# A change to a kernel

A Trainium2 kernel in Tile for eight cores. Each change is traced through the code before it is run; then its result is given, and at the end why.

## The inputs

From the reference program:

~~~python
D_MODEL = 1024
BATCH = 1
SEQ = 1024
DEPTH = 1
NSA_HEADS = 8
NSA_KV_GROUPS = 2
NSA_GROUP = NSA_HEADS // NSA_KV_GROUPS
NSA_HEAD_DIM = 64
ROPE_DIM = NSA_HEAD_DIM // 4
ROPE_THETA = 500000.0
CMP_BLOCK = 32
CMP_STRIDE = 16
CMP_HIDDEN = 256
SLC_BLOCK = 64
SLC_TOPK = 16
WINDOW = 512
Q_BLOCK = 128
RET_HEADS = 4
RET_QK_DIM = 128
RET_V_DIM = 256
RET_CHUNK = 128
RET_ROPE_THETA = 10000.0
D_FF = 2816
CONV_WIDTH = 3
EPS = 1e-6
NEG = -1e30
NSA_Q_W = NSA_HEADS * NSA_HEAD_DIM
NSA_KV_W = NSA_KV_GROUPS * NSA_HEAD_DIM
RET_QK_W = RET_HEADS * RET_QK_DIM
RET_V_W = RET_HEADS * RET_V_DIM
IN_SPLITS = (NSA_Q_W, 6 * NSA_KV_W, 3 * NSA_HEADS, RET_QK_W, RET_QK_W, RET_V_W, RET_V_W, 2 * D_MODEL)
IN_PROJ_W = sum(IN_SPLITS)
kernel_name = 'hybrid_nsa_retention_convffn'
_drawn_inputs = setup_float32
def setup_float32(seed: int = 0) -> dict:
    key = jax.random.key(0)
    ks = jax.random.split(key, 20)
    f32 = jnp.float32
    L = DEPTH
    def nrm(k, shape, fan_in):
        return jax.random.normal(k, shape, f32) * (fan_in ** -0.5)
    def gain(k, shape):
        return 1.0 + 0.02 * jax.random.normal(k, shape, f32)
    return {
        'x': jax.random.normal(ks[0], (BATCH, SEQ, D_MODEL), f32),
        'norm_mix_w': gain(ks[1], (L, D_MODEL)),
        'w_in': nrm(ks[2], (L, D_MODEL, IN_PROJ_W), D_MODEL),
        'cmp_pe_k': 0.02 * jax.random.normal(ks[3], (L, CMP_BLOCK, NSA_HEAD_DIM), f32),
        'cmp_w1_k': nrm(ks[4], (L, CMP_BLOCK * NSA_HEAD_DIM, CMP_HIDDEN), CMP_BLOCK * NSA_HEAD_DIM),
        'cmp_w2_k': nrm(ks[5], (L, CMP_HIDDEN, NSA_HEAD_DIM), CMP_HIDDEN),
        'cmp_pe_v': 0.02 * jax.random.normal(ks[6], (L, CMP_BLOCK, NSA_HEAD_DIM), f32),
        'cmp_w1_v': nrm(ks[7], (L, CMP_BLOCK * NSA_HEAD_DIM, CMP_HIDDEN), CMP_BLOCK * NSA_HEAD_DIM),
        'cmp_w2_v': nrm(ks[8], (L, CMP_HIDDEN, NSA_HEAD_DIM), CMP_HIDDEN),
        'w_nsa_branch': nrm(ks[9], (L, NSA_Q_W, D_MODEL), NSA_Q_W),
        'ret_gn_w': gain(ks[10], (L, RET_HEADS, RET_V_DIM)),
        'w_ret_branch': nrm(ks[11], (L, RET_V_W, D_MODEL), RET_V_W),
        'w_mix_out': nrm(ks[12], (L, D_MODEL, D_MODEL), D_MODEL),
        'norm_ffn_w': gain(ks[13], (L, D_MODEL)),
        'w_ffn_up': nrm(ks[14], (L, D_MODEL, 2 * D_FF), D_MODEL),
        'ffn_conv_w': nrm(ks[15], (L, CONV_WIDTH, 2 * D_FF), CONV_WIDTH),
        'ffn_conv_b': 0.01 * jax.random.normal(ks[16], (L, 2 * D_FF), f32),
        'w_ffn_down': nrm(ks[17], (L, D_FF, D_MODEL), D_FF),
        'norm_final_w': gain(ks[18], (D_MODEL,)),
    }
def setup_float32(seed=0):
    import zlib
    import numpy as np
    out = dict(_drawn_inputs(seed))
    spreads = {}
    factors = {'norm_mix_w': 3.577,
     'cmp_pe_k': 64.0,
     'cmp_pe_v': 64.0,
     'ret_gn_w': 8.0,
     'norm_ffn_w': 11.746,
     'ffn_conv_b': 24.031,
     'norm_final_w': 8.435}
    for name, (base, spread) in spreads.items():
        noise = np.random.default_rng([zlib.crc32(name.encode()), seed]).standard_normal(out[name].shape)
        drawn = base * np.exp(spread * noise) if base else spread * noise
        out[name] = jnp.asarray(drawn.astype(out[name].dtype))
    for name, factor in factors.items():
        out[name] = (out[name] * factor).astype(out[name].dtype)
    return out
def setup_inputs():
    return {k: jnp.asarray(v).astype(jnp.bfloat16) for k, v in setup_float32(0).items()}
~~~

## The kernel

This version passes the check below.

~~~python
import numpy as np
import ml_dtypes
from contextlib import ExitStack
import concourse.bass as bass
import concourse.tile as tile
from concourse import mybir
BF = mybir.dt.bfloat16
F32 = mybir.dt.float32
ACT = mybir.ActivationFunctionType
ALU = mybir.AluOpType
AX = mybir.AxisListType
NPBF = ml_dtypes.bfloat16
S = 1024
EPS = 1e-6
NEG = -1e30
FF = 352
GROUPS = [list(range(8))]
def input_shard_spec():
    q = ("core_b", "hbm")
    return {
        "cmp_w1_k": (None, None, q),
        "cmp_w1_v": (None, None, q),
        "cmp_w2_k": (None, q, None),
        "cmp_w2_v": (None, q, None),
    }
def _rope(dim, theta):
    half = dim // 2
    inv = np.power(np.float32(theta), -np.arange(half, dtype=np.float32) / half)
    ang = np.arange(S, dtype=np.float32)[:, None] * inv[None, :].astype(np.float32)
    return np.cos(ang).astype(np.float64), np.sin(ang).astype(np.float64)
def _tables():
    ident = np.eye(128)
    p = np.arange(128)
    diag = np.where(p[None, :] > p[:, None], NEG, 0.0)
    far = np.where(p[None, :] <= p[:, None], NEG, 0.0)
    swap_r = np.zeros((128, 128))
    for d in range(64):
        swap_r[d + 64, d] = -1.0
        swap_r[d, d + 64] = 1.0
    causal01 = (p[None, :] >= p[:, None]).astype(np.float64)
    t = np.arange(S)
    c = np.arange(128)
    cmp_ok = (16 * c[None, :] + 31 <= t[:, None]) & (c[None, :] < 63)
    cmp_bias = np.where(cmp_ok, 0.0, NEG)
    cmp_tc = cmp_bias[:, 0:64].reshape(8, 128, 64).transpose(1, 0, 2).reshape(128, 512)
    masks = np.concatenate([diag, diag.T, far, far.T, swap_r, causal01, cmp_tc], axis=1)
    cn, sn = _rope(16, 500000.0)
    rope_n = np.concatenate([cn, cn, -sn, sn], axis=1).reshape(8, 128, 32).transpose(1, 0, 2)
    cr, sr = _rope(128, 10000.0)
    cr = np.concatenate([cr.T, cr.T], 0)
    sr = np.concatenate([sr.T, sr.T], 0)
    ret = np.zeros((4, 4, 128, S))
    for h in range(4):
        lg = np.log1p(-np.exp2(-5.0 - h))
        qd = np.exp(lg * t)[None, :]
        kd = np.exp(-lg * t)[None, :] * (128.0 ** -0.5)
        ret[h, 0], ret[h, 1] = cr * qd, sr * qd
        ret[h, 2], ret[h, 3] = cr * kd, sr * kd
    pick = np.zeros((3, 64, S))
    for b in range(3):
        pick[b, b] = 1.0
    valid0 = (p >= 31).astype(np.float32)[:, None]
    return dict(
        ident=ident.astype(NPBF), masks=masks.astype(NPBF), cmp_ct=cmp_bias.T.astype(NPBF).copy(),
        rope_n=rope_n.astype(np.float32).copy(), ret=ret.reshape(4, 4 * 128, S).astype(NPBF),
        valid0=valid0, pick=pick.astype(NPBF),
    )
def kernel(tc, ins, outs):
    nc = tc.nc
    T = {k: nc.inline_tensor(v, name="tab_" + k) for k, v in _tables().items()}
    x = ins["x"][0]
    w_in = ins["w_in"][0].rearrange("(k p) c -> p k c", p=128)
    out = outs[0][0]
    pid = nc.sync.snap(nc.sync.partition_id())
    grp = nc.sync.snap(pid // 4)
    rh = nc.sync.snap(pid // 2)
    vpid = nc.vector.snap(nc.vector.partition_id())
    vg4 = nc.vector.snap((vpid // 4) * 4)
    vg = nc.vector.snap(vpid // 4)
    vp2 = nc.vector.snap((vpid // 2) * 2)
    mm = nc.tensor.matmul
    V, A, PE = nc.vector, nc.scalar, nc.tensor
    D = nc.sync.dma_start
    DA = nc.scalar.dma_start
    K = tc.keep_in_program_order
    def KD(**k):
        return K(D(**k))
    def KA(**k):
        return K(DA(**k))
    es = ExitStack()
    with tc.manual_schedule(engines={mybir.EngineType.PE}), es:
        W = es.enter_context(tc.sbuf_pool(name="W", bufs=1))
        psA = es.enter_context(tc.psum_pool(name="psA", bufs=4))
        psB = es.enter_context(tc.psum_pool(name="psB", bufs=1))
        psC = es.enter_context(tc.psum_pool(name="psC", bufs=2))
        psD = es.enter_context(tc.psum_pool(name="psD", bufs=1))
        def bank(shape=(128, 512), dt=F32):
            return psA.tile(list(shape), dt, name="bank", tag="bank")
        def fbank(shape=(128, 512), dt=F32):
            return psB.tile(list(shape), dt, name="fbank", tag="fbank")
        def cbank(shape=(128, 512), dt=F32):
            return psC.tile(list(shape), dt, name="cbank", tag="cbank")
        def dbank(shape=(128, 512), dt=F32):
            return psD.tile(list(shape), dt, name="dbank", tag="dbank")
        def exchange(dst, src, pat, how):
            with tc.collective(replica_groups=GROUPS, shared_outs=[dst], sems=1) as cc:
                (recv,) = cc.sems
                inc = cc.remote_dma_broadcast_einops(dst, src, remote_sem=recv, **{how: pat})
                cc.wait_inc(recv, inc, acquire=[dst])
        def allgather(dst, src):
            exchange(dst, src, "R p f -> S p R f", "repeat")
        def gather(pairs):
            with tc.collective(replica_groups=GROUPS, shared_outs=[d for d, _ in pairs], sems=len(pairs)) as cc:
                incs = [cc.remote_dma_broadcast_einops(d, s_, remote_sem=sem, repeat="R p f -> S p R f") for (d, s_), sem in zip(pairs, cc.sems)]
                for (d, _), sem, inc in zip(pairs, cc.sems, incs):
                    cc.wait_inc(sem, inc, acquire=[d])
        def wt(shape, name, dt=BF, pool=None, **k):
            return (pool or W).tile(list(shape), dt, name=name, **k)
        ident = wt([128, 128], "ident")
        msk = wt([128, 6 * 128 + 512], "msk")
        m_diag, m_diagT, m_far, m_farT, swap_r, causal01 = (msk[:, z * 128:(z + 1) * 128] for z in range(6))
        cmp_tc = msk[:, 768:1280].rearrange("p (i c) -> p i c", c=64)
        wret = wt([128, 8, 1024], "wret", tag="wret")
        wnsa = wt([128, 4, 1024], "wnsa")
        wmix = wt([128, 8, 1024], "wmix")
        orT = wt([128, 8, 128], "orT")
        hTa = wt([128, 8, 4, 128], "hTa", tag="bigA")
        hTb = wt([128, 8, 4, 128], "hTb", tag="bigB")
        xT = wt([128, 8, 128], "xT")
        ones_bf = wt([128, 128], "ones_bf")
        cvec = wt([8, FF], "cvec")
        nvec = wt([8, 128], "nvec")
        cvT = wt([128, 3, 8], "cvT", F32)
        wnf = wt([128, 8], "wnf", F32)
        V.memset(ones_bf[:], 1.0)
        cneg = wt([128, 8], "cneg", F32)
        V.memset(cneg[:], -0.5)
        epsb = wt([128, 1], "epsb", F32)
        V.memset(epsb[:], EPS)
        early, half = ExitStack(), ExitStack()
        S1 = half.enter_context(tc.sbuf_pool(name="S1", bufs=1))
        X = half.enter_context(tc.sbuf_pool(name="X", bufs=3))
        E = early.enter_context(tc.sbuf_pool(name="E", bufs=1))
        xt = wt([128, 1024], "xt", pool=E)
        wnm = wt([128, 1024], "wnm", pool=E)
        wkv = wt([128, 8, 768], "wkv", pool=E)
        wq3 = wt([128, 8, 196], "wq3", pool=E)
        tabq = wt([128, 8, 32], "tabq", F32, pool=E)
        tabk = wt([128, 1, 32], "tabk", F32, pool=E)
        wqr = wt([128, 8, 128], "wqr", pool=E)
        wkr = wt([128, 8, 128], "wkr", pool=E)
        tabr = wt([128, 4, S], "tabr", pool=E)
        wgr = wt([128, 8, 128], "wgr", pool=S1)
        wgm = wt([128, 8, 256], "wgm", pool=S1)
        w1 = wt([128, 32, 128], "w1", pool=S1)
        w2 = wt([128, 128], "w2", pool=S1)
        pe2 = wt([32, 128], "pe2", pool=S1)
        peT = wt([128, 32], "peT", pool=S1)
        gnwb = wt([128, 128], "gnwb", pool=S1)
        valid0 = wt([128, 1], "valid0", F32, pool=S1)
        cmp_ct = wt([128, S], "cmp_ct", pool=S1)
        def wslice(dst, off, n):
            KD(out=dst, in_=w_in[:, :, bass.ds(off, n)])
        KD(out=xt[:], in_=x[bass.ds(pid * 128, 128), :])
        DA(out=ident[:], in_=T["ident"][:, :])
        KD(out=wnm[:], in_=ins["norm_mix_w"][0:1, :].to_broadcast([128, 1024]))
        for k in range(0, 8, 4):
            KD(out=wkv[:, k:k + 4], in_=w_in[:, k:k + 4, 512:1280])
        KD(out=tabk[:], in_=T["rope_n"][:, bass.ds(pid, 1), :])
        ssq = wt([128, 1], "ssq", F32)
        xn = wt([128, 1024], "xn", pool=E)
        junk = wt([128, 1024], "junk", pool=E)
        A.activation(out=junk[:], in_=xt[:], func=ACT.Square, accum_out=ssq[:])
        V.tensor_scalar(out=ssq[:], in0=ssq[:], scalar1=1.0 / 1024, scalar2=EPS, op0=ALU.mult, op1=ALU.add)
        nc.gpsimd.tensor_tensor(out=ssq[:], in0=ssq[:], in1=cneg[:, 0:1], op=ALU.pow)
        V.scalar_tensor_tensor(out=xn[:], in0=xt[:], scalar=ssq[:], in1=wnm[:], op0=ALU.mult, op1=ALU.mult)
        hs = [wt([128, 4, 128], f"hs{z}", pool=E) for z in range(2)]
        for z in range(2):
            tp = bank((128, 4, 128), BF)
            for k in range(4):
                PE.transpose(tp[:, k, :], xn[:, (z * 4 + k) * 128:(z * 4 + k + 1) * 128], ident[:])
            if z:
                A.copy(out=hs[z][:], in_=tp[:])
            else:
                V.tensor_copy(out=hs[z][:], in_=tp[:])
        flat = "p r k t -> p r (k t)"
        gather([(hTa[:].rearrange(flat), hs[0][:].rearrange("p k t -> p (k t)")),
                (hTb[:].rearrange(flat), hs[1][:].rearrange("p k t -> p (k t)"))])
        def hT(k, c):
            return (hTa, hTb)[k // 4][:, c * 4:(c + 1) * 4, k % 4, :]
        def hTt(k, i):
            return (hTa, hTb)[k // 4][:, i, k % 4, :]
        V.memset(w1[:], 0.0)
        V.memset(w2[:], 0.0)
        gate = wt([1, 8], "gate")
        KD(out=gate[0:1, 0:1], in_=hTa[0:1, 7, 0, 0:1])
        wslice(wq3[:, :, 0:64], pid * 64, 64)
        wslice(wq3[:, :, 64:192], pid * 128 + 2328, 128)
        with nc.allow_non_contiguous_dma(reason="three gate columns"):
            wslice(wq3[:, :, 192:195], pid * 3 + 1280, 3)
        KD(out=tabq[:], in_=T["rope_n"][:, :, :])
        wslice(wqr[:], rh * 128 + 1304, 128)
        KD(out=pe2[:, 0:64], in_=ins["cmp_pe_k"][0])
        KD(out=pe2[:, 64:128], in_=ins["cmp_pe_v"][0])
        for n, nm in enumerate("kv"):
            o = n * 64
            KD(out=w1[o:o + 64, :, o:o + 64], in_=ins["cmp_w1_" + nm][0].rearrange("(l d) h -> d l h", d=64))
            KD(out=w2[o:o + 64, o:o + 64], in_=ins["cmp_w2_" + nm][0])
        wslice(wkr[:], rh * 128 + 1816, 128)
        KD(out=msk[:], in_=T["masks"][:, :])
        for z in range(2):
            KD(out=tabr[:, z * 2:z * 2 + 2, :], in_=T["ret"][bass.ds(rh, 1), z * 256:(z + 1) * 256, :].rearrange("o (a p) s -> p (o a) s", p=128))
        wslice(wgr[:], pid * 128 + 3352, 128)
        KD(out=cmp_ct[:], in_=T["cmp_ct"][:, :])
        KD(out=valid0[:], in_=T["valid0"][:, :])
        KD(out=gnwb[:], in_=ins["ret_gn_w"][0].rearrange("h e -> (h e)")[None, bass.ds(pid * 128, 128)].to_broadcast([128, 128]))
        wslice(wgm[:], pid * 256 + 4376, 256)
        def rope16(buf, tab, shape):
            t1 = X.tile(list(shape) + [16], F32, name="rp1", bufs=2)
            t2 = X.tile(list(shape) + [16], F32, name="rp2", bufs=2)
            V.tensor_tensor(out=t1[:], in0=buf[..., 0:16], in1=tab[0], op=ALU.mult)
            V.tensor_tensor(out=t2[..., 0:8], in0=buf[..., 8:16], in1=tab[1], op=ALU.mult)
            V.tensor_tensor(out=t2[..., 8:16], in0=buf[..., 0:8], in1=tab[2], op=ALU.mult)
            V.tensor_tensor(out=buf[..., 0:16], in0=t1[:], in1=t2[:], op=ALU.add)
        kvs = wt([128, 2, 4, 64], "kvs", pool=E)
        snd = wt([128, 2, 3, 128], "snd", pool=E)
        pk0, pk1 = bank(), bank()
        for c, p in ((0, pk0), (1, pk1)):
            for k in range(8):
                mm(p[:, 0:384], lhsT=hs[k // 4][:, k % 4, :], rhs=wkv[:, k, c * 384:(c + 1) * 384], start=(k == 0), stop=(k == 7))
        p0 = pk0[:, 0:384].rearrange("p (s g d) -> p g s d", g=2, d=64)
        p1 = pk1[:, 0:384].rearrange("p (s g d) -> p g s d", g=2, d=64)
        V.tensor_copy(out=kvs[:, :, 0, :], in_=p0[:, :, 2, :])
        V.tensor_copy(out=kvs[:, :, 1, :], in_=p1[:, :, 1, :])
        A.copy(out=kvs[:, :, 2:4, :], in_=p0[:, :, 0:2, :])
        A.copy(out=snd[:, :, 2, 0:64], in_=p1[:, :, 0, :])
        A.copy(out=snd[:, :, 2, 64:128], in_=p1[:, :, 2, :])
        for z in range(2):
            tp = bank((128, 4, 128), BF)
            for k in range(4):
                PE.transpose(tp[:, k, :], xt[:, (z * 4 + k) * 128:(z * 4 + k + 1) * 128], ident[:])
            A.copy(out=xT[:, z * 4:z * 4 + 4, :], in_=tp[:])
        tb = tabk[:].rearrange("p o (g f) -> p o g f", g=1)
        rope16(kvs[:, :, 0:2, :], [tb[..., a:b].to_broadcast([128, 2, 2, b - a]) for a, b in ((0, 16), (16, 24), (24, 32))], (128, 2, 2))
        tp = cbank((128, 2, 2, 128), BF)
        for g in range(2):
            for a in (1, 0):
                PE.transpose(tp[:, g, a, :], kvs[:, g, 2 * a:2 * a + 2, :].rearrange("p s d -> p (s d)"), ident[:])
        V.tensor_copy(out=snd[:, :, 0:2, :], in_=tp[:])
        kvall = wt([128, 8, 2, 3, 128], "kvall", pool=S1)
        allgather(kvall[:].rearrange("p r g a t -> p r (g a t)"), snd[:].rearrange("p g a t -> p (g a t)"))
        qraw = wt([128, 8, 64], "qraw", pool=S1)
        vr = wt([128, 8, 128], "vr", pool=S1)
        gt = wt([128, 8, 3], "gt", F32, pool=S1)
        for i in range(0, 8, 2):
            p = bank((128, 2, 256))
            for u in range(2):
                for k in range(8):
                    mm(p[:, u, 0:195], lhsT=hTt(k, i + u), rhs=wq3[:, k, 0:195], start=(k == 0), stop=(k == 7))
            A.copy(out=qraw[:, i:i + 2, :], in_=p[:, :, 0:64])
            V.tensor_copy(out=vr[:, i:i + 2, :], in_=p[:, :, 64:192])
            A.activation(out=gt[:, i:i + 2, :], in_=p[:, :, 192:195], func=ACT.Tanh, scale=0.5)
        rope16(qraw[:], [tabq[:, :, a:b] for a, b in ((0, 16), (16, 24), (24, 32))], (128, 8))
        qr = wt([128, S], "qr", pool=S1)
        kr = wt([128, S], "kr", pool=S1)
        def ret_rope(raw, dst, ti, cs):
            p2 = bank()
            mm(p2[:], lhsT=swap_r, rhs=raw[:], start=True, stop=True)
            t1 = X.tile([128, 512], BF, name="t1")
            t2 = X.tile([128, 512], BF, name="t2")
            V.tensor_tensor(out=t1[:], in0=p2[:], in1=tabr[:, ti + 1, cs], op=ALU.mult)
            V.tensor_tensor(out=t2[:], in0=raw[:], in1=tabr[:, ti, cs], op=ALU.mult)
            V.tensor_tensor(out=dst[:, cs], in0=t1[:], in1=t2[:], op=ALU.add)
        def ret_proj():
            pend = []
            for n, (w, dst, ti, c) in enumerate(((wqr, qr, 0, 0), (wkr, kr, 2, 0), (wqr, qr, 0, 1), (wkr, kr, 2, 1))):
                p = (fbank, dbank)[n % 2]()
                for k in range(8):
                    mm(p[:], lhsT=w[:, k, :], rhs=hT(k, c), start=(k == 0), stop=(k == 7))
                    if k == 3 and pend:
                        ret_rope(*pend.pop())
                    yield
                raw = X.tile([128, 512], BF, name="raw")
                A.copy(out=raw[:], in_=p[:])
                pend.append((raw, dst, ti, slice(c * 512, (c + 1) * 512)))
            yield
            ret_rope(*pend.pop())
            while True:
                yield
        qz = wt([128, S], "qz", pool=S1)
        qa = wt([128, S], "qa", pool=S1)
        V.memset(qz[64:128, :], 0.0)
        V.memset(qa[64:128, :], 0.0)
        for c in range(2):
            tp = cbank((64, 4, 128), BF)
            for z in range(4):
                PE.transpose(tp[:, z, :], qraw[:, c * 4 + z, :], ident[:])
            V.tensor_copy(out=qz[0:64, c * 512:(c + 1) * 512], in_=tp[:].rearrange("p a t -> p (a t)"))
            A.copy(out=qa[0:64, c * 512:(c + 1) * 512], in_=tp[:].rearrange("p a t -> p (a t)"))
        ks = wt([128, 4, 256], "ks", pool=S1)
        kw = wt([128, 4, 256], "kw", pool=S1)
        kc = wt([128, 128], "kc", pool=S1)
        cmpT = wt([128, S], "cmpT", pool=S1)
        vsw = wt([128, 8, 2, 65], "vsw", pool=S1)
        vc = wt([128, 65], "vc", pool=S1)
        V.memset(vc[:], 0.0)
        V.memset(vc[:, 64:65], 2.0)
        V.memset(vsw[:, :, :, 64:65], 2.0)
        V.memset(kc[:], 0.0)
        KD(out=ks[64:128], in_=T["pick"][1].rearrange("p (r t) -> p r t", r=4))
        KD(out=kw[64:128], in_=T["pick"][2].rearrange("p (r t) -> p r t", r=4))
        KD(out=kc[64:128, :], in_=T["pick"][0, :, 0:128])
        def pick(a, rows=slice(0, 128)):
            return kvall[rows, :, bass.ds(vg, 1), a, :].rearrange("p r g t -> p (r g) t")
        V.tensor_copy(out=cmpT[:].rearrange("p (r t) -> p r t", r=8), in_=pick(1))
        V.tensor_copy(out=ks[0:64].rearrange("p a (r t) -> p (a r) t", t=128), in_=pick(0, slice(0, 64)))
        V.tensor_copy(out=kw[0:64].rearrange("p a (r t) -> p (a r) t", t=128), in_=pick(0, slice(64, 128)))
        V.tensor_copy(out=vsw[:, :, :, 0:64], in_=pick(2).rearrange("p r (b d) -> p r b d", b=2))
        ksf = ks[:].rearrange("p r t -> p (r t)")
        kwf = kw[:].rearrange("p r t -> p (r t)")
        rp = ret_proj()
        def step(g, n=1):
            for _ in range(n):
                next(g)
        def weave_more():
            step(rp, 12)
        tp = cbank((128, 32), BF)
        PE.transpose(tp[:], pe2[:], ident[0:32, 0:32])
        V.tensor_copy(out=peT[:], in_=tp[:])
        ph = cbank((128, 64))
        for l in range(32):
            mm(ph[:, 0:63], lhsT=w1[:, l, :], rhs=cmpT[:, l:l + 62 * 16 + 1:16], start=(l == 0), stop=(l == 31), skip_group_check=True)
        for l in range(32):
            mm(ph[:, 63:64], lhsT=w1[:, l, :], rhs=peT[:, l:l + 1], start=(l == 0), stop=(l == 31), skip_group_check=True)
        hb = wt([128, 64], "hb", F32, pool=S1)
        g1 = wt([128, 64], "cg1", F32, pool=S1)
        g2 = wt([128, 64], "cg2", F32, pool=S1)
        hid = wt([128, 64], "hid", pool=S1)
        V.tensor_copy(out=g1[:], in_=ph[:])
        V.tensor_scalar(out=hb[:], in0=g1[:], scalar1=g1[:, 63:64], scalar2=None, op0=ALU.add)
        V.tensor_tensor(out=g1[:], in0=hb[:], in1=hb[:], op=ALU.mult)
        V.tensor_scalar(out=g1[:], in0=g1[:], scalar1=0.044715, scalar2=1.0, op0=ALU.mult, op1=ALU.add)
        V.tensor_tensor(out=g1[:], in0=g1[:], in1=hb[:], op=ALU.mult)
        A.activation(out=g2[:], in_=g1[:], func=ACT.Tanh, scale=0.7978845608028654)
        V.tensor_scalar(out=hb[:], in0=hb[:], scalar1=0.5, scalar2=None, op0=ALU.mult)
        V.scalar_tensor_tensor(out=hid[:], in0=g2[:], scalar=1.0, in1=hb[:], op0=ALU.add, op1=ALU.mult)
        weave_more()
        pc = cbank((128, 64))
        mm(pc[:], lhsT=w2[:], rhs=hid[:], start=True, stop=True)
        csend = wt([128, 64], "csend", F32, pool=S1)
        call = wt([128, 8, 64], "call", F32, pool=S1)
        V.tensor_copy(out=csend[:], in_=pc[:])
        allgather(call[:], csend[:])
        def loads():
            for k in range(0, 8, 2):
                KA(out=wret[:, k:k + 2], in_=ins["w_ret_branch"][0].rearrange("(k p) c -> p k c", p=128)[:, k:k + 2, :])
                yield
            for k in range(0, 4, 2):
                KA(out=wnsa[:, k:k + 2], in_=ins["w_nsa_branch"][0].rearrange("(k p) c -> p k c", p=128)[:, k:k + 2, :])
                yield
            for k in range(0, 8, 2):
                KA(out=wmix[:, k:k + 2], in_=ins["w_mix_out"][0].rearrange("(k p) c -> p k c", p=128)[:, k:k + 2, :])
                yield
            while True:
                yield
        ld = loads()
        grs = wt([128, 8, 128], "grs", pool=S1)
        gms = wt([128, 2, 8, 128], "gms", pool=S1)
        def filler():
            for h in range(2):
                p = fbank((128, 4, 128))
                for z in range(4):
                    for k in range(8):
                        mm(p[:, z, :], lhsT=hTt(k, h * 4 + z), rhs=wgr[:, k, :], start=(k == 0), stop=(k == 7))
                        if k % 4 == 3:
                            yield
                th = X.tile([128, 4, 128], BF, name="th", bufs=2)
                A.activation(out=th[:], in_=p[:], func=ACT.Tanh, scale=0.5)
                g1 = X.tile([128, 4, 128], BF, name="g1", bufs=2)
                V.scalar_tensor_tensor(out=g1[:], in0=th[:], scalar=1.0, in1=p[:], op0=ALU.add, op1=ALU.mult)
                V.tensor_tensor(out=grs[:, h * 4:h * 4 + 4, :], in0=g1[:], in1=gnwb[:].rearrange("p (o f) -> p o f", o=1).to_broadcast([128, 4, 128]), op=ALU.mult)
            for g in range(2):
                for c in range(2):
                    p = fbank()
                    for k in range(8):
                        mm(p[:], lhsT=wgm[:, k, g * 128:(g + 1) * 128], rhs=hT(k, c), start=(k == 0), stop=(k == 7))
                        yield
                    A.activation(out=gms[:, g, c * 4:c * 4 + 4, :], in_=p[:].rearrange("p (s t) -> p s t", t=128), func=ACT.Tanh, scale=0.5)
            while True:
                yield
        fl_ = [filler()]
        def fill(n=1):
            for _ in range(n):
                next(fl_[0])
        mx = wt([128, 8, 3, 2], "mx", F32, pool=S1)
        nmx = wt([128, 8, 67], "nmx", pool=S1)
        mx1 = wt([128, 8, 3], "mx1", F32, pool=S1)
        V.memset(mx[:], -3.0e38)
        V.memset(nmx[:], 0.0)
        def s1(i):
            q = qz[:, i * 128:(i + 1) * 128]
            jobs = []
            for b, key in ((1, ksf), (2, kwf)):
                blocks = list(range(0 if b == 1 else max(0, i - 4), i + 1))
                for n, a in enumerate(range(0, len(blocks), 4)):
                    bl = blocks[a:a + 4]
                    if b == 2 and len(blocks) == 5:
                        bl = blocks[0:3] if n == 0 else blocks[3:5]
                    def job(bl=bl, b=b, key=key, n=n):
                        p = bank()
                        wdt = 128 * len(bl)
                        masks = [(bi, m_diag) for bi in range(len(bl)) if bl[bi] == i]
                        if b == 2 and i - 4 in bl:
                            masks.append((bl.index(i - 4), m_far))
                        mm(p[:, 0:wdt], lhsT=q, rhs=key[:, bl[0] * 128:bl[0] * 128 + wdt], start=True, stop=not masks)
                        for z, (bi, m_) in enumerate(masks):
                            mm(p[:, bi * 128:(bi + 1) * 128], lhsT=ident[:], rhs=m_, start=False, stop=(z == len(masks) - 1))
                        V.reduce_max(out=mx[:, i, b, n:n + 1], in_=p[:, 0:wdt], axis=AX.X)
                    jobs.append(job)
            return jobs
        def s1c(i):
            q = qz[:, i * 128:(i + 1) * 128]
            p = cbank((128, 64))
            mm(p[:], lhsT=q, rhs=kc[:, 0:64], start=True, stop=False)
            mm(p[:], lhsT=ident[:], rhs=cmp_tc[:, i, :], start=False, stop=True)
            V.reduce_max(out=mx[:, i, 0, 0:1], in_=p[:], axis=AX.X)
        def put_max(h0):
            V.tensor_reduce(out=mx1[:, h0:h0 + 4, :], in_=mx[:, h0:h0 + 4], axis=AX.X, op=ALU.max)
            V.tensor_scalar(out=nmx[:, h0:h0 + 4, 64:67], in0=mx1[:, h0:h0 + 4, :], scalar1=-1.0, scalar2=None, op0=ALU.mult)
            p = cbank((67, 512))
            for z in range(4):
                mm(p[:, z * 128:(z + 1) * 128], lhsT=nmx[:, h0 + z, :], rhs=ident[:], start=True, stop=True)
            V.tensor_copy(out=qa[64:67, h0 * 128:h0 * 128 + 512], in_=p[64:67, :])
        def s2(c):
            jobs = []
            for j in range(8):
                for b, key, P in ((1, ksf, Ps), (2, kwf, Pw)):
                    lo = max(c * 512, j * 128)
                    hi = min((c + 1) * 512, S if b == 1 else j * 128 + 640)
                    if lo >= hi:
                        continue
                    def job(b=b, key=key, P=P, j=j, lo=lo, hi=hi):
                        p = bank()
                        masks = []
                        if lo == j * 128:
                            masks.append((0, m_diagT))
                        if b == 2 and (j + 4) * 128 >= lo and (j + 5) * 128 <= hi:
                            masks.append(((j + 4) * 128 - lo, m_farT))
                        mm(p[:, 0:hi - lo], lhsT=key[:, j * 128:(j + 1) * 128], rhs=qa[:, lo:hi], start=True, stop=not masks)
                        for z, (o, m_) in enumerate(masks):
                            mm(p[:, o:o + 128], lhsT=ident[:], rhs=m_, start=False, stop=(z == len(masks) - 1))
                        A.activation(out=P[j][:, lo - j * 128:hi - j * 128], in_=p[:, 0:hi - lo], func=ACT.Exp, scale=0.125)
                    jobs.append(job)
            def jobc():
                p = bank()
                mm(p[:], lhsT=kc[:], rhs=qa[:, c * 512:(c + 1) * 512], start=True, stop=False)
                mm(p[:], lhsT=ident[:], rhs=cmp_ct[:, c * 512:(c + 1) * 512], start=False, stop=True)
                A.activation(out=Pc[:, c * 512:(c + 1) * 512], in_=p[:], func=ACT.Exp, scale=0.125)
            jobs.append(jobc)
            return jobs
        oas = wt([128, 8, 64], "oas", pool=S1)
        rec = wt([128, 8, 3], "rec", F32, pool=S1)
        coef = wt([128, 8, 3], "coef", F32, pool=S1)
        def pv(i):
            p = cbank((128, 3, 65))
            for b, P, lo in ((1, Ps, 0), (2, Pw, max(0, i - 4))):
                for j in range(lo, i + 1):
                    mm(p[:, b, :], lhsT=P[j][:, (i - j) * 128:(i - j + 1) * 128], rhs=vsw[:, j, b - 1, :], start=(j == lo), stop=(j == i))
            mm(p[:, 0, :], lhsT=Pc[:, i * 128:(i + 1) * 128], rhs=vc[:], start=True, stop=True)
            V.reciprocal(out=rec[:, i, :], in_=p[:, :, 64])
            V.scalar_tensor_tensor(out=coef[:, i, :], in0=gt[:, i, :], scalar=1.0, in1=rec[:, i, :], op0=ALU.add, op1=ALU.mult)
            if i == 0:
                V.tensor_tensor(out=coef[:, 0, 0:1], in0=coef[:, 0, 0:1], in1=valid0[:], op=ALU.mult)
            oa = X.tile([128, 64], F32, name="oa")
            V.tensor_scalar(out=oa[:], in0=p[:, 0, 0:64], scalar1=coef[:, i, 0:1], scalar2=None, op0=ALU.mult)
            V.scalar_tensor_tensor(out=oa[:], in0=p[:, 1, 0:64], scalar=coef[:, i, 1:2], in1=oa[:], op0=ALU.mult, op1=ALU.add)
            V.scalar_tensor_tensor(out=oas[:, i, :], in0=p[:, 2, 0:64], scalar=coef[:, i, 2:3], in1=oa[:], op0=ALU.mult, op1=ALU.add)
        oret = wt([128, 8, 128], "oret", F32, pool=S1)
        st6 = wt([128, 8, 6], "st6", F32, pool=S1)
        stats = wt([128, 8, 2], "stats", F32, pool=S1)
        state = dbank((128, 128))
        scs, krts, sbfs = {}, {}, {}
        def retention():
            for n in range(9):
                if n < 8:
                    ns = slice(n * 128, (n + 1) * 128)
                    p = bank((128, 128))
                    mm(p[:], lhsT=kr[:, ns], rhs=qr[:, ns], start=True, stop=True)
                    scs[n] = X.tile([128, 128], BF, name="sc")
                    V.tensor_tensor(out=scs[n][:], in0=p[:], in1=causal01, op=ALU.mult)
                    if n < 7:
                        pk = cbank((128, 128), BF)
                        PE.transpose(pk[:], kr[:, ns], ident[:])
                        krts[n] = X.tile([128, 128], BF, name="krt")
                        A.copy(out=krts[n][:], in_=pk[:])
                yield
                if n:
                    m = n - 1
                    ms = slice(m * 128, (m + 1) * 128)
                    po = bank((128, 128))
                    mm(po[:], lhsT=scs[m][:], rhs=vr[:, m, :], start=True, stop=(m == 0))
                    if m < 7:
                        mm(state[:], lhsT=krts[m][:], rhs=vr[:, m, :], start=(m == 0), stop=(m == 6), skip_group_check=True)
                    if m:
                        mm(po[:], lhsT=qr[:, ms], rhs=sbfs[m][:], start=False, stop=True)
                    if m < 7:
                        sbfs[m + 1] = X.tile([128, 128], BF, name="sbf")
                        A.copy(out=sbfs[m + 1][:], in_=state[:])
                    yield
                    V.bn_stats(out=st6[:, m, :], in_=po[:])
                    A.copy(out=oret[:, m, :], in_=po[:])
                    V.bn_aggr(out=stats[:, m, :], in_=st6[:, m, :])
            while True:
                yield
        jobs = [j for i in range(8) for j in s1(i)]
        for z, job in enumerate(jobs):
            job()
            step(rp, 1 if z < 22 else 2)
        step(rp, 4)
        early.close()
        L = half.enter_context(tc.sbuf_pool(name="L", bufs=1, reuse_waits="tile"))
        Ps = [wt([128, S - 128 * j], f"Ps{j}", pool=L) for j in range(8)]
        Pw = [wt([128, min(640, S - 128 * j)], f"Pw{j}", pool=L) for j in range(8)]
        Pc = wt([128, S], "Pc", pool=L)
        cs_ = wt([128, 64], "cs_", pool=S1)
        with nc.allow_low_precision(reason="bf16 operand of the next matmul"):
            V.tensor_reduce(out=cs_[:], in_=call[:, bass.ds(vg4, 4), :].rearrange("p r c -> p c r"), axis=AX.X, op=ALU.add)
        V.tensor_copy(out=kc[0:64, 0:63], in_=cs_[0:64, 0:63])
        tp = cbank((64, 128), BF)
        PE.transpose(tp[:], cs_[:], ident[:])
        V.tensor_copy(out=vc[0:63, 0:64], in_=tp[0:63, 64:128])
        for i in range(8):
            s1c(i)
            fill(1)
            if i == 3:
                put_max(0)
        put_max(4)
        rt = retention()
        jobs = s2(0) + s2(1)
        for z, job in enumerate(jobs):
            job()
            step(rt, 1)
            if z % 3 == 2:
                next(ld)
        step(rt, 20)
        stall = wt([128, 8, 16], "stall", F32, pool=S1)
        allgather(stall[:], stats[:].rearrange("p a b -> p (a b)"))
        for i in range(8):
            pv(i)
            fill(3)
            next(ld)
        oax = wt([128, 8, 64], "oax")
        exchange(oax[:], oas[:], "R p S f -> S p R f", "rearrange")
        mean = wt([128, 8], "mean", F32, pool=S1)
        var = wt([128, 8], "var", F32, pool=S1)
        dif = wt([128, 8], "dif", F32, pool=S1)
        st2 = wt([128, 2, 8, 2], "st2", F32, pool=S1)
        V.tensor_copy(out=st2[:].rearrange("p r a b -> p r (a b)"), in_=stall[:, bass.ds(vp2, 2), :])
        V.tensor_tensor(out=mean[:], in0=st2[:, 0, :, 0], in1=st2[:, 1, :, 0], op=ALU.add)
        V.tensor_scalar(out=mean[:], in0=mean[:], scalar1=0.5, scalar2=None, op0=ALU.mult)
        V.tensor_tensor(out=dif[:], in0=st2[:, 0, :, 0], in1=st2[:, 1, :, 0], op=ALU.subtract)
        V.tensor_tensor(out=dif[:], in0=dif[:], in1=dif[:], op=ALU.mult)
        V.tensor_tensor(out=var[:], in0=st2[:, 0, :, 1], in1=st2[:, 1, :, 1], op=ALU.add)
        V.tensor_scalar(out=var[:], in0=var[:], scalar1=0.5, scalar2=EPS, op0=ALU.mult, op1=ALU.add)
        V.scalar_tensor_tensor(out=var[:], in0=dif[:], scalar=0.25, in1=var[:], op0=ALU.mult, op1=ALU.add)
        nc.gpsimd.tensor_tensor(out=var[:], in0=var[:], in1=cneg[:], op=ALU.pow)
        V.tensor_scalar(out=var[:], in0=var[:], scalar1=0.5, scalar2=None, op0=ALU.mult)
        ors = wt([128, 8, 128], "ors", pool=L)
        fill(16)
        for i in range(8):
            on = X.tile([128, 128], BF, name="on")
            V.tensor_scalar(out=on[:], in0=oret[:, i, :], scalar1=mean[:, i:i + 1], scalar2=var[:, i:i + 1], op0=ALU.subtract, op1=ALU.mult)
            V.tensor_tensor(out=ors[:, i, :], in0=on[:], in1=grs[:, i, :], op=ALU.mult)
        orx = wt([128, 8, 128], "orx")
        exchange(orx[:], ors[:], "R p S f -> S p R f", "rearrange")
        fill(60)
        gm = wt([128, 8, 2, 128], "gm")
        exchange(gm[:], gms[:], "R p g S f -> S p R g f", "rearrange")
        gmf = gm[:].rearrange("p r g t -> p (r g) t")
        for _ in range(12):
            next(ld)
        oaT = wt([128, 4, 128], "oaT")
        tp = cbank((128, 4, 128), BF)
        oaf = oax[:].rearrange("p r f -> p (r f)")
        for k in range(4):
            PE.transpose(tp[:, k, :], oaf[:, k * 128:(k + 1) * 128], ident[:])
        V.tensor_copy(out=oaT[:], in_=tp[:])
        for z in range(2):
            tp = cbank((128, 4, 128), BF)
            for k in range(4):
                PE.transpose(tp[:, k, :], orx[:, z * 4 + k, :], ident[:])
            V.tensor_copy(out=orT[:, z * 4:z * 4 + 4, :], in_=tp[:])
        pas, pbs = [], []
        for z in range(2):
            pa = bank((128, 4, 128))
            for c in range(4):
                c0 = (z * 4 + c) * 128
                for k in range(4):
                    mm(pa[:, c, :], lhsT=wnsa[:, k, c0:c0 + 128], rhs=oaT[:, k, :], start=(k == 0), stop=(k == 3))
            pas.append(pa)
        for z in range(2):
            pb = bank((128, 4, 128))
            for c in range(4):
                c0 = (z * 4 + c) * 128
                for k in range(8):
                    mm(pb[:, c, :], lhsT=wret[:, k, c0:c0 + 128], rhs=orT[:, k, :], start=(k == 0), stop=(k == 7))
            pbs.append(pb)
        half.close()
        S2 = es.enter_context(tc.sbuf_pool(name="S2", bufs=1, reuse_waits="tile"))
        X = es.enter_context(tc.sbuf_pool(name="X2", bufs=3, reuse_waits="tile"))
        wup = wt([128, 8, 2, FF], "wup", pool=S2)
        up_src = ins["w_ffn_up"][0].rearrange("(k p) (g c) -> p k g c", p=128, g=2)
        for k in range(0, 8, 4):
            for g in range(2):
                KD(out=wup[:, k:k + 4, g], in_=up_src[:, k:k + 4, g, bass.ds(pid * FF, FF)])
        KD(out=cvec[0:6, :], in_=ins["ffn_conv_w"][0].rearrange("j (g c) -> (j g) c", g=2)[:, bass.ds(pid * FF, FF)])
        KD(out=cvec[6:8, :], in_=ins["ffn_conv_b"][0].rearrange("(g c) -> g c", g=2)[:, bass.ds(pid * FF, FF)])
        KD(out=nvec[:], in_=ins["norm_ffn_w"][0].rearrange("(k p) -> k p", p=128))
        wfin = wt([128, 1024], "wfin", pool=S2)
        wdn = [wt([128, 8, 1024], f"wdn{j}", pool=S2) for j in range(3)]
        dn_src = ins["w_ffn_down"][0].rearrange("(r q) c -> q r c", q=FF)
        def load_down(j):
            n = min(128, FF - j * 128)
            for r in range(0, 8, 2):
                KD(out=wdn[j][0:n, r:r + 2, :], in_=dn_src[j * 128:j * 128 + n, r:r + 2, :])
        load_down(0)
        tp = cbank((128, 4, 8), BF)
        for a in range(3):
            n = min(128, FF - a * 128)
            PE.transpose(tp[0:n, a, :], cvec[:, a * 128:a * 128 + n], ident[0:8, 0:8])
        PE.transpose(tp[:, 3, :], nvec[:], ident[0:8, 0:8])
        V.tensor_copy(out=cvT[:, 0:2], in_=tp[:, 0:2])
        V.tensor_copy(out=cvT[0:96, 2], in_=tp[0:96, 2])
        V.tensor_copy(out=wnf[:], in_=tp[:, 3])
        mT = wt([128, 8, 128], "mT", pool=S2)
        for z in range(2):
            ma = X.tile([128, 4, 128], F32, name="ma", bufs=2)
            mb = X.tile([128, 4, 128], F32, name="mb", bufs=2)
            V.scalar_tensor_tensor(out=ma[:], in0=gmf[:, z * 4:z * 4 + 4, :], scalar=1.0, in1=pas[z][:], op0=ALU.add, op1=ALU.mult)
            V.scalar_tensor_tensor(out=mb[:], in0=gmf[:, 8 + z * 4:12 + z * 4, :], scalar=1.0, in1=pbs[z][:], op0=ALU.add, op1=ALU.mult)
            V.tensor_tensor(out=mT[:, z * 4:z * 4 + 4, :], in0=ma[:], in1=mb[:], op=ALU.add)
        x1 = wt([128, 8, 128], "x1", pool=S2)
        x1w = wt([128, 8, 128], "x1w", pool=S2)
        x1all = [wt([128, 8, 4, 128], f"x1all{z}", tag=("bigA", "bigB")[z]) for z in range(2)]
        pss = dbank((128, 128))
        sqs = []
        def add_sq(z):
            for c in range(2):
                k = z * 2 + c
                mm(pss[:], lhsT=ones_bf[:], rhs=sqs[z][:, c, :], start=(k == 0), stop=(k == 7), skip_group_check=True)
        pairs = []
        for z in range(4):
            p = bank((128, 2, 128))
            for c in range(2):
                c0 = (z * 2 + c) * 128
                for k in range(8):
                    mm(p[:, c, :], lhsT=wmix[:, k, c0:c0 + 128], rhs=mT[:, k, :], start=(k == 0), stop=(k == 7))
            x1f = X.tile([128, 2, 128], F32, name="x1f", bufs=2)
            x1q = X.tile([128, 2, 128], BF, name="x1q", bufs=4)
            V.scalar_tensor_tensor(out=x1f[:], in0=p[:], scalar=0.5, in1=xT[:, z * 2:z * 2 + 2, :], op0=ALU.mult, op1=ALU.add)
            for c in range(2):
                V.tensor_scalar(out=x1w[:, z * 2 + c, :], in0=x1f[:, c, :], scalar1=wnf[:, z * 2 + c:z * 2 + c + 1], scalar2=None, op0=ALU.mult)
            A.activation(out=x1q[:], in_=x1f[:], func=ACT.Square)
            A.copy(out=x1[:, z * 2:z * 2 + 2, :], in_=x1f[:])
            sqs.append(x1q)
            if z:
                add_sq(z - 1)
            pairs.append((x1all[z // 2][:, :, (z % 2) * 2:(z % 2) * 2 + 2, :].rearrange("p r k t -> p r (k t)"), x1w[:, z * 2:z * 2 + 2, :].rearrange("p k t -> p (k t)")))
        add_sq(3)
        rs = wt([128, 128], "rs", F32, pool=S2)
        rsall = wt([128, 8, 128], "rsall", F32, pool=S2)
        V.tensor_scalar(out=rs[:], in0=pss[:], scalar1=1.0 / 1024, scalar2=EPS, op0=ALU.mult, op1=ALU.add)
        V.reciprocal(out=rs[:], in_=rs[:])
        A.activation(out=rs[:], in_=rs[:], func=ACT.Sqrt)
        gather(pairs + [(rsall[:], rs[:])])
        KD(out=gate[0:1, 1:2], in_=x1all[1][0:1, 7, 0, 0:1])
        load_down(1)
        load_down(2)
        KD(out=wfin[:], in_=ins["norm_final_w"][None, :].to_broadcast([128, 1024]))
        act = [wt([128, 8, 128], f"act{j}", pool=S2) for j in range(3)]
        actx = [wt([128, 8, 128], f"actx{j}", pool=S2) for j in range(3)]
        for j in range(3):
            n = min(128, FF - j * 128)
            cvs = []
            for g in range(2):
                u = X.tile([128, 1026], BF, name="u", bufs=2)
                V.memset(u[:, 0:2], 0.0)
                pp = [bank(), bank()]
                for z in range(2):
                    if j == 0:
                        for k in range(z * 4, z * 4 + 4):
                            for c in range(2):
                                mm(pp[c][0:n], lhsT=wup[:, k, g, j * 128:j * 128 + n], rhs=x1all[k // 4][:, c * 4:c * 4 + 4, k % 4, :], start=(k == 0), stop=(k == 7))
                    else:
                        c = z
                        for k in range(8):
                            mm(pp[c][0:n], lhsT=wup[:, k, g, j * 128:j * 128 + n], rhs=x1all[k // 4][:, c * 4:c * 4 + 4, k % 4, :], start=(k == 0), stop=(k == 7))
                for c in range(2):
                    V.tensor_tensor(out=u[0:n, 2 + c * 512:514 + c * 512], in0=pp[c][0:n], in1=rsall[0:n, c * 4:c * 4 + 4, :].rearrange("p r t -> p (r t)"), op=ALU.mult)
                t = X.tile([128, S], F32, name="t", bufs=2)
                A.activation(out=t[0:n], in_=u[0:n, 2:1026], func=ACT.Identity, scale=cvT[0:n, j, 4 + g:5 + g], bias=cvT[0:n, j, 6 + g:7 + g])
                V.scalar_tensor_tensor(out=t[0:n], in0=u[0:n, 1:1025], scalar=cvT[0:n, j, 2 + g:3 + g], in1=t[0:n], op0=ALU.mult, op1=ALU.add)
                V.scalar_tensor_tensor(out=t[0:n], in0=u[0:n, 0:1024], scalar=cvT[0:n, j, g:g + 1], in1=t[0:n], op0=ALU.mult, op1=ALU.add)
                cvs.append(t)
            sg = X.tile([128, S], BF, name="sg", bufs=1)
            A.activation(out=sg[0:n], in_=cvs[0][0:n], func=ACT.Silu)
            V.tensor_tensor(out=act[j][0:n].rearrange("p r t -> p (r t)"), in0=sg[0:n], in1=cvs[1][0:n], op=ALU.mult)
            exchange(actx[j][0:n], act[j][0:n], "R p S f -> S p R f", "rearrange")
        po = [fbank(), dbank()]
        for n in range(2):
            for k in range(4):
                mm(po[n][:, k * 128:(k + 1) * 128], lhsT=x1[:, n * 4 + k, :], rhs=ident[:], start=(k == 0), stop=False, skip_group_check=True)
        for j in range(3):
            m = min(128, FF - j * 128)
            for r in range(8):
                for n in range(2):
                    mm(po[n][:], lhsT=actx[j][0:m, r, :], rhs=wdn[j][0:m, r, n * 512:(n + 1) * 512], start=False, stop=(j == 2 and r == 7), skip_group_check=True)
        fs = wt([128, 2], "fs", F32, pool=S2)
        fr = wt([128, 1], "fr", F32, pool=S2)
        fo = wt([128, 1024], "fo", pool=S2)
        fall = wt([128, 8, 1024], "fall", tag="wret")
        for n in range(2):
            junk2 = X.tile([128, 512], BF, name="junk2", bufs=1)
            A.activation(out=junk2[:], in_=po[n][:], func=ACT.Square, accum_out=fs[:, n:n + 1])
        V.tensor_tensor(out=fr[:], in0=fs[:, 0:1], in1=fs[:, 1:2], op=ALU.add)
        V.tensor_scalar(out=fr[:], in0=fr[:], scalar1=1.0 / 1024, scalar2=EPS, op0=ALU.mult, op1=ALU.add)
        nc.gpsimd.tensor_tensor(out=fr[:], in0=fr[:], in1=cneg[:, 0:1], op=ALU.pow)
        for n in range(2):
            V.scalar_tensor_tensor(out=fo[:, n * 512:(n + 1) * 512], in0=po[n][:], scalar=fr[:], in1=wfin[:, n * 512:(n + 1) * 512], op0=ALU.mult, op1=ALU.mult)
        allgather(fall[:], fo[:])
        D(out=out.rearrange("(r p) f -> p r f", p=128), in_=fall[:])
~~~

## The check

Each version is built for the chip and then run in the instruction-level simulator with its race detector on. The run must end, and the outputs must be finite and agree with the reference within bounds. A version can fail by a data race, a semaphore race, a deadlock, NaN or inf, wrong values, a read of memory that it has not written, or a refusal by the build. The simulator fills memory that was never written with NaN and refuses most reads of bytes that still belong to an earlier tile. Tile gives a tile its slot at its first write; tiles of one tag take their slots in the order in which the code first writes them, while other ready work may be reordered; a deadlock over slots is found when the kernel is built.

## Change 1, to the kernel above

~~~diff
--- before.py
+++ after.py
@@ -4,6 +4,8 @@
 import concourse.bass as bass
 import concourse.tile as tile
 from concourse import mybir
+from concourse.kernels.custom_comms.operand import get_peer_info
+from concourse.libnrt import ArmIdentity
 BF = mybir.dt.bfloat16
 F32 = mybir.dt.float32
 ACT = mybir.ActivationFunctionType
@@ -65,6 +67,11 @@
         rope_n=rope_n.astype(np.float32).copy(), ret=ret.reshape(4, 4 * 128, S).astype(NPBF),
         valid0=valid0, pick=pick.astype(NPBF),
     )
+def _peer(arm, rank):
+    want = arm.logical - arm.logical % 8 + rank
+    node = arm.node_id_4
+    dst = next(a for a in (ArmIdentity(node * 128 + k, n=256) for k in range(128)) if a.logical == want)
+    return get_peer_info(arm.pa, dst.pa), get_peer_info(dst.pa, arm.pa)
 def kernel(tc, ins, outs):
     nc = tc.nc
     T = {k: nc.inline_tensor(v, name="tab_" + k) for k, v in _tables().items()}
@@ -167,6 +174,10 @@
         for k in range(0, 8, 4):
             KD(out=wkv[:, k:k + 4], in_=w_in[:, k:k + 4, 512:1280])
         KD(out=tabk[:], in_=T["rope_n"][:, bass.ds(pid, 1), :])
+        wslice(wq3[:, :, 0:64], pid * 64, 64)
+        wslice(wq3[:, :, 64:192], pid * 128 + 2328, 128)
+        with nc.allow_non_contiguous_dma(reason="three gate columns"):
+            wslice(wq3[:, :, 192:195], pid * 3 + 1280, 3)
         ssq = wt([128, 1], "ssq", F32)
         xn = wt([128, 1024], "xn", pool=E)
         junk = wt([128, 1024], "junk", pool=E)
@@ -194,27 +205,24 @@
         V.memset(w2[:], 0.0)
         gate = wt([1, 8], "gate")
         KD(out=gate[0:1, 0:1], in_=hTa[0:1, 7, 0, 0:1])
-        wslice(wq3[:, :, 0:64], pid * 64, 64)
-        wslice(wq3[:, :, 64:192], pid * 128 + 2328, 128)
-        with nc.allow_non_contiguous_dma(reason="three gate columns"):
-            wslice(wq3[:, :, 192:195], pid * 3 + 1280, 3)
         KD(out=tabq[:], in_=T["rope_n"][:, :, :])
         wslice(wqr[:], rh * 128 + 1304, 128)
+        KD(out=gate[0:1, 2:3], in_=hTb[0:1, 7, 0, 0:1])
         KD(out=pe2[:, 0:64], in_=ins["cmp_pe_k"][0])
         KD(out=pe2[:, 64:128], in_=ins["cmp_pe_v"][0])
         for n, nm in enumerate("kv"):
             o = n * 64
             KD(out=w1[o:o + 64, :, o:o + 64], in_=ins["cmp_w1_" + nm][0].rearrange("(l d) h -> d l h", d=64))
             KD(out=w2[o:o + 64, o:o + 64], in_=ins["cmp_w2_" + nm][0])
+        KD(out=msk[:], in_=T["masks"][:, :])
         wslice(wkr[:], rh * 128 + 1816, 128)
-        KD(out=msk[:], in_=T["masks"][:, :])
         for z in range(2):
             KD(out=tabr[:, z * 2:z * 2 + 2, :], in_=T["ret"][bass.ds(rh, 1), z * 256:(z + 1) * 256, :].rearrange("o (a p) s -> p (o a) s", p=128))
         wslice(wgr[:], pid * 128 + 3352, 128)
+        wslice(wgm[:], pid * 256 + 4376, 256)
+        KD(out=gnwb[:], in_=ins["ret_gn_w"][0].rearrange("h e -> (h e)")[None, bass.ds(pid * 128, 128)].to_broadcast([128, 128]))
         KD(out=cmp_ct[:], in_=T["cmp_ct"][:, :])
         KD(out=valid0[:], in_=T["valid0"][:, :])
-        KD(out=gnwb[:], in_=ins["ret_gn_w"][0].rearrange("h e -> (h e)")[None, bass.ds(pid * 128, 128)].to_broadcast([128, 128]))
-        wslice(wgm[:], pid * 256 + 4376, 256)
         def rope16(buf, tab, shape):
             t1 = X.tile(list(shape) + [16], F32, name="rp1", bufs=2)
             t2 = X.tile(list(shape) + [16], F32, name="rp2", bufs=2)
@@ -274,7 +282,7 @@
         def ret_proj():
             pend = []
             for n, (w, dst, ti, c) in enumerate(((wqr, qr, 0, 0), (wkr, kr, 2, 0), (wqr, qr, 0, 1), (wkr, kr, 2, 1))):
-                p = (fbank, dbank)[n % 2]()
+                p = dbank()
                 for k in range(8):
                     mm(p[:], lhsT=w[:, k, :], rhs=hT(k, c), start=(k == 0), stop=(k == 7))
                     if k == 3 and pend:
@@ -381,7 +389,7 @@
                 V.tensor_tensor(out=grs[:, h * 4:h * 4 + 4, :], in0=g1[:], in1=gnwb[:].rearrange("p (o f) -> p o f", o=1).to_broadcast([128, 4, 128]), op=ALU.mult)
             for g in range(2):
                 for c in range(2):
-                    p = fbank()
+                    p = (fbank, dbank)[c * g]()
                     for k in range(8):
                         mm(p[:], lhsT=wgm[:, k, g * 128:(g + 1) * 128], rhs=hT(k, c), start=(k == 0), stop=(k == 7))
                         yield
@@ -492,7 +500,7 @@
                         pk = cbank((128, 128), BF)
                         PE.transpose(pk[:], kr[:, ns], ident[:])
                         krts[n] = X.tile([128, 128], BF, name="krt")
-                        A.copy(out=krts[n][:], in_=pk[:])
+                        V.tensor_copy(out=krts[n][:], in_=pk[:])
                 yield
                 if n:
                     m = n - 1
@@ -505,7 +513,7 @@
                         mm(po[:], lhsT=qr[:, ms], rhs=sbfs[m][:], start=False, stop=True)
                     if m < 7:
                         sbfs[m + 1] = X.tile([128, 128], BF, name="sbf")
-                        A.copy(out=sbfs[m + 1][:], in_=state[:])
+                        V.tensor_copy(out=sbfs[m + 1][:], in_=state[:])
                     yield
                     V.bn_stats(out=st6[:, m, :], in_=po[:])
                     A.copy(out=oret[:, m, :], in_=po[:])
@@ -516,6 +524,8 @@
         for z, job in enumerate(jobs):
             job()
             step(rp, 1 if z < 22 else 2)
+            if z >= 6:
+                fill(1)
         step(rp, 4)
         early.close()
         L = half.enter_context(tc.sbuf_pool(name="L", bufs=1, reuse_waits="tile"))
@@ -547,7 +557,7 @@
         allgather(stall[:], stats[:].rearrange("p a b -> p (a b)"))
         for i in range(8):
             pv(i)
-            fill(3)
+            fill(2)
             next(ld)
         oax = wt([128, 8, 64], "oax")
         exchange(oax[:], oas[:], "R p S f -> S p R f", "rearrange")
@@ -623,7 +633,6 @@
             n = min(128, FF - j * 128)
             for r in range(0, 8, 2):
                 KD(out=wdn[j][0:n, r:r + 2, :], in_=dn_src[j * 128:j * 128 + n, r:r + 2, :])
-        load_down(0)
         tp = cbank((128, 4, 8), BF)
         for a in range(3):
             n = min(128, FF - a * 128)
@@ -674,6 +683,7 @@
         A.activation(out=rs[:], in_=rs[:], func=ACT.Sqrt)
         gather(pairs + [(rsall[:], rs[:])])
         KD(out=gate[0:1, 1:2], in_=x1all[1][0:1, 7, 0, 0:1])
+        load_down(0)
         load_down(1)
         load_down(2)
         KD(out=wfin[:], in_=ins["norm_final_w"][None, :].to_broadcast([128, 1024]))
@@ -727,5 +737,13 @@
         nc.gpsimd.tensor_tensor(out=fr[:], in0=fr[:], in1=cneg[:, 0:1], op=ALU.pow)
         for n in range(2):
             V.scalar_tensor_tensor(out=fo[:, n * 512:(n + 1) * 512], in0=po[n][:], scalar=fr[:], in1=wfin[:, n * 512:(n + 1) * 512], op0=ALU.mult, op1=ALU.mult)
-        allgather(fall[:], fo[:])
-        D(out=out.rearrange("(r p) f -> p r f", p=128), in_=fall[:])
+        with tc.collective(replica_groups=GROUPS, shared_outs=[fall[:]], sems=1) as cc:
+            (recv,) = cc.sems
+            for arm in tc.SwitchCoreId([mybir.EngineType.Pool], n=256):
+                rank = arm.logical % 8
+                to, _ = _peer(arm, 0)
+                cc.remote_dma(fall[:, rank, :], fo[:], remote_sem=recv, pid=to.peer_pid, routing_id=to.peer_routing_id, dma_engine_mask=to.peer_dma_mask)
+                if rank == 0:
+                    total = sum(bin(_peer(arm, r)[1].peer_dma_mask).count("1") for r in range(8))
+                    cc.wait_inc(recv, total, acquire=[fall[:]])
+        D(out=out.rearrange("(r p) f -> p r f", p=128), in_=fall[:], cond=(pid == 0))
~~~

### Trace

**Step 1. The diff, hunk by hunk.**
- Imports add `get_peer_info` and `ArmIdentity`.
- `_peer(arm, rank)` is a build-time helper that returns routing records in both directions.
- Three `wslice(wq3...)` loads move up, ahead of the first gather. They fill wq3 (pool E) columns 0:64, 64:192 and 192:195.
- A new `KD` reads `hTb[0:1, 7, 0, 0:1]` into `gate[0:1, 2:3]`. The loads of msk, wkr, wgm and gnwb are reordered.
- `ret_proj` takes `dbank()` on all four trips (psD, one slot).
- `filler` takes `(fbank, dbank)[c * g]()`, so only g=1, c=1 uses psD.
- The krt and sbf copies move from ScalarE to VectorE.
- The s1 loop gains `fill(1)` for z >= 6, and the pv loop drops from `fill(3)` to `fill(2)`.
- `load_down(0)` moves behind the second gate.
- The last allgather becomes sends to rank 0 only, with a conditional store.

**Step 2. The wq3 move.** wq3 is tile `[128, 8, 196]`, read by `rhs=wq3[:, k, 0:195]`. The three loads cover 64 + 128 + 3 = 195 columns, so every byte read is written. The offset 2328 is 512+768+24+512+512, where the v part begins, unchanged. No data wait is attached to these loads; the context manager for the three gate columns moved with its load. This closes.

**Step 3. The new gate.** Could the sync queue block on something queued behind it? The read of hTb waits for the second half of the first gather. That gather needs hs[1], hence xt, wnm and ident. xt and wnm are on sync ahead of the gate, and ident is on the scalar queue. The gather's own chain uses Square, the gpsimd pow, VectorE and transposes, none of which reads pe2, w1, msk or any later load. Peers pass through the same earlier code. `gate` is `[1, 8]` bf16; column 2 is disjoint from columns 0 and 1. hTb is later replaced by `x1all[1]` under tag bigB, and this reader is one more access to release, completed long before. No cycle appears.

**Step 4. Reordered loads.** msk, wgm and gnwb have no write that they must follow. The w1 and w2 loads still follow `V.memset(w1[:], 0.0)` and its partner in the code. All loads precede the pick loads for ks, kw and kc, as before.

**Step 5. ret_proj on one bank.** Trip n=0 writes psD over 8 matmuls, then `A.copy(out=raw[:], in_=p[:])`. Trip n=1, k=0 takes the single slot and waits for that copy. The copy needs only matmuls already earlier on TensorE, plus a raw slot. raw has 3 slots; n=3 reuses that of n=0, whose `ret_rope` is called at trip 1, k=3. No circular wait. Yields are 32 plus 1. The steps are 12 + 22 + 2·2 + 4 = 42, so the final `ret_rope`, reached at call 34, runs before `early.close()` frees tabr.

**Step 6. The filler's count.** s1 jobs: for b=1, four blocks of i give one and four give two, 12; b=2 likewise 12; total 24. `z >= 6` gives 18 fills. s1c adds 8, making 26. pv adds 16, making 42. `fill(16)` makes 58. The filler has 16 yields for wgr and 4·8 for wgm, 48 in all, and call 49 issues the last activation. grs is complete at call 17, before ors reads it; gms is complete inside `fill(16)`, before its exchange. The counts hold.

**Step 7. Does the filler's dbank meet state?** The g=1, c=1 tile is first written at call 41, inside pv(7). state is a psD tile first written in retention at m=0. Retention has 1 + 8·2 = 17 yields. The s2 jobs number 9 + 17 = 26, each with one step, then `step(rt, 20)`, so state's last matmul and its copy at m=6 are issued before pv(0). First writes on psD run ret_proj four times, state, filler, pss, po[1]. The filler tile is finished and read at call 49, before `pss`. fbank runs h=0, h=1, (0,0), (0,1), (1,0), then po[0]. The order in code agrees with the order of slots.

**Step 8. Early fills.** From z=6 on the filler reads wgr, hTt and gnwb. Its th and g1 tiles have 2 slots each for two trips. None of this lives in E, so `early.close()` takes nothing from it.

**Step 9. Copies on VectorE.** `V.tensor_copy(out=krts[n][:], in_=pk[:])` reads bf16 PSUM and writes SBUF, with one PSUM input. The Trainium skill's PSUM page allows VectorE reads of any aligned dtype. For sbf the source is fp32 state in mid-accumulation, and that page says a synchronised read there is allowed. The matmul at m+1 follows the read as a write after a read, on tracked tiles. Banks are therefore not accessed at once.

**Step 10. load_down(0).** wdn[0] is first read by `rhs=wdn[j][0:m, ...]` in the final loop, well after the load. The gate in front waits for x1all, which needs no wdn. A delay only.

**Step 11. The final send.** Each arm sends fo `[128, 1024]` bf16 to `fall[:, rank, :]`, the same shape. Slots 0..7 are disjoint, and rank 0 sends to itself, so all eight slots of rank 0's fall are written. The wait counts mask bits of routes r to rank 0: `_peer(arm, r)[1]` is `get_peer_info(dst.pa, arm.pa)`, the direction senders use in `to`. If each engine posts one, the total matches all eight sends exactly, so no partial count passes. The Trainium skill does not say how these builder calls count, and their lines are not printed. On ranks 1..7 nothing waits on recv and nothing increments it.

**Step 12. fall and the conditional store.** fall takes tag wret. wret's last reader is the pb matmuls; readiness for remote writes is declared through `shared_outs=[fall[:]]`. On rank 0 the store follows `acquire=[fall[:]]`. On other ranks fall is never written, but `cond=(pid == 0)` skips the read, with pid a sync register and the store on sync. Could outputs of ranks 1..7 then be missed? The check's choice of core is not in the printed lines.

**Step 13. Weighing.** Bank handoffs, counts and lifetimes close. The riskiest new access is rank 0's read of fall after eight point-to-point sends, closed by `cc.wait_inc(recv, total, acquire=[fall[:]])`. The remaining doubt is the unseen counting and which core's output is compared. The forecast is a pass.

Verdict before the run: it passes the check (chance of passing: 80 in 100).

### Result

The version passed the check.

## Why change 1 passed

A near version deadlocked:

~~~text
concourse.bass_interp.DeadlockException: Deadlock detected!
Tile fbank_564 (needed by I-565, InstMatmult from kernel.py::382) is waiting for a slot of tag 'fbank' (without tag= or offset=, a tile's tag is its name) of pool 'psB' (bufs=1); all of that tag's slots are held by fbank_552.
If the tiles on a line above must be live at the same time, raise bufs= for their tag or give some of them another tag.
Core 0, ins I-566, InstMatmult from kernel.py::382 deadlocked waiting for instruction I-565, InstMatmult from kernel.py::382 to start in instruction I-566
[cut]
~~~

From that version to this one:

~~~diff
--- before.py
+++ after.py
@@ -283,5 +283,5 @@
             pend = []
             for n, (w, dst, ti, c) in enumerate(((wqr, qr, 0, 0), (wkr, kr, 2, 0), (wqr, qr, 0, 1), (wkr, kr, 2, 1))):
-                p = (fbank, dbank)[n % 2]()
+                p = dbank()
                 for k in range(8):
                     mm(p[:], lhsT=w[:, k, :], rhs=hT(k, c), start=(k == 0), stop=(k == 7))
@@ -390,5 +390,5 @@
             for g in range(2):
                 for c in range(2):
-                    p = (fbank, dbank)[c]()
+                    p = (fbank, dbank)[c * g]()
                     for k in range(8):
                         mm(p[:], lhsT=wgm[:, k, g * 128:(g + 1) * 128], rhs=hT(k, c), start=(k == 0), stop=(k == 7))
@@ -747,3 +747,3 @@
                     total = sum(bin(_peer(arm, r)[1].peer_dma_mask).count("1") for r in range(8))
                     cc.wait_inc(recv, total, acquire=[fall[:]])
-        D(out=out.rearrange("(r p) f -> p r f", p=128), in_=fall[:])
+        D(out=out.rearrange("(r p) f -> p r f", p=128), in_=fall[:], cond=(pid == 0))
~~~

The easiest place to break was the new `fill(1)` in the s1 loop. It interleaves `filler` with `ret_proj` on TensorE, whose order `manual_schedule` fixes, and psB and psD each have one slot.

After `weave_more` and the steps of z = 0 to 6, `ret_proj` has made 19 calls. Trip n=2 opened at call 17 and is copied out only at call 25. The near version put that trip on fbank, so the filler's first matmul, at z=6, needed a slot whose holder still had matmuls queued behind it.

The message fits: fbank_564, needed by I-565, waits for fbank_552. By position, line 382 is the wgr matmul, and fbank_552 is the n=2 tile. Counting tiles and instructions in one series, its first matmul is 553, and z = 5 and z = 6 add five items each (a bank tile, two matmuls, a reduce_max and one `ret_proj` matmul), which makes the filler's tile 564. `p = dbank()` leaves fbank to the filler alone until `po`.

`(fbank, dbank)[c * g]()` closes a second case (not run). With `[c]`, trip (0,1) opens dbank at call 25, inside s1c, and finishes in pv, while `state` needs dbank in between. Now only (1,1) uses dbank, at calls 41 to 48, after `state` is done.

The rule comes from the code and the message: a single slot cannot be wanted while its open tile's remaining writers come later in the same engine's order. In the earlier kernel the first `fill` followed `step(rp, 4)`.

On a chip. No chip run of this version is shown, and a pass in the simulator leaves that open.

The trace in hindsight. The forecast was right. Step 7 decided it: it lists the users of psD and psB in order and shows `state` finished before the filler's dbank trip. Step 5 keeps `ret_proj` on psD alone. Neither states the overlap at z=6 as a question.

The counts recompute: 24 s1 jobs, 18 fills, 42 calls before `fill(16)`, 42 `ret_proj` steps, 17 retention yields, 26 s2 jobs.

Step 11 is false in "On ranks 1..7 nothing waits on recv and nothing increments it": the join pads the other arms up to rank 0's total, and announced counts are awaited at kernel end.

Step 11's "If each engine posts one" and step 12's view of `shared_outs` were assumptions. The pass shows that the check accepts the count and the store by pid 0 only.

To carry over. When work is interleaved into an ordered TensorE stream, list which generators hold an open tile of each single-slot PSUM tag at every interleaving point, and check that none opens a tag that another still has matmuls to write.
